# A change to a kernel

A Trainium2 kernel in raw Bass. Each change is traced through the code before it is run; then its result is given, and at the end why.

## The inputs

From the reference program:

~~~python
D_MODEL = 1024
BATCH = 1
SEQ = 1024
DEPTH = 1
POOL_WIDTH = D_MODEL // 2
POOL_WINDOWS = (2, 4, 8, 16)
POOL_GROUP = POOL_WIDTH // len(POOL_WINDOWS)
LRU_WIDTH = D_MODEL - POOL_WIDTH
LRU_HEADS = 8
LRU_HEAD_DIM = LRU_WIDTH // LRU_HEADS
CONV_WIDTH = 4
LRU_C = 8.0
MIX_WIDTH = POOL_WIDTH + LRU_WIDTH
IN_WIDTH = POOL_WIDTH + 2 * LRU_WIDTH
D_FF = ((8 * D_MODEL // 3 + 255) // 256) * 256
EPS = 1e-6
kernel_name = "hymba_pool_rglru_block"
_drawn_inputs = setup_inputs
def setup_inputs(seed: int = 0) -> dict:
    key = jax.random.key(seed)
    ks = jax.random.split(key, 24)
    f32 = jnp.float32
    def nrm(k, shape, fan_in):
        return jax.random.normal(k, shape, f32) * (fan_in ** -0.5)
    def gain(k, shape):
        return 1.0 + 0.05 * jax.random.normal(k, shape, f32)
    x = jax.random.normal(ks[0], (BATCH, SEQ, D_MODEL), f32)
    ln1_g = gain(ks[1], (DEPTH, D_MODEL))
    w_in = nrm(ks[2], (DEPTH, D_MODEL, IN_WIDTH), D_MODEL)
    pool_w = nrm(ks[3], (DEPTH, len(POOL_WINDOWS), POOL_GROUP, POOL_GROUP), POOL_GROUP)
    pool_scale = 1.0 + 0.1 * jax.random.normal(ks[4], (DEPTH, POOL_WIDTH), f32)
    conv_w = nrm(ks[5], (DEPTH, CONV_WIDTH, LRU_WIDTH), CONV_WIDTH)
    conv_b = 0.02 * jax.random.normal(ks[6], (DEPTH, LRU_WIDTH), f32)
    w_a = nrm(ks[7], (DEPTH, LRU_HEADS, LRU_HEAD_DIM, LRU_HEAD_DIM), LRU_HEAD_DIM)
    b_a = 0.02 * jax.random.normal(ks[8], (DEPTH, LRU_WIDTH), f32)
    w_i = nrm(ks[9], (DEPTH, LRU_HEADS, LRU_HEAD_DIM, LRU_HEAD_DIM), LRU_HEAD_DIM)
    b_i = 0.02 * jax.random.normal(ks[10], (DEPTH, LRU_WIDTH), f32)
    u = jax.random.uniform(ks[11], (DEPTH, LRU_WIDTH), f32, minval=0.9, maxval=0.999)
    s = u ** (1.0 / LRU_C)
    lam = jnp.log(s) - jnp.log1p(-s)
    gn_pool_g = gain(ks[12], (DEPTH, POOL_WIDTH))
    gn_lru_g = gain(ks[13], (DEPTH, LRU_WIDTH))
    w_out = nrm(ks[14], (DEPTH, MIX_WIDTH, D_MODEL), MIX_WIDTH)
    ln2_g = gain(ks[15], (DEPTH, D_MODEL))
    w_ffn_gate = nrm(ks[16], (DEPTH, D_MODEL, D_FF), D_MODEL)
    w_ffn_up = nrm(ks[17], (DEPTH, D_MODEL, D_FF), D_MODEL)
    w_ffn_down = nrm(ks[18], (DEPTH, D_FF, D_MODEL), D_FF)
    lnf_g = gain(ks[19], (D_MODEL,))
    return {"x": x, "ln1_g": ln1_g, "w_in": w_in, "pool_w": pool_w, "pool_scale": pool_scale,
            "conv_w": conv_w, "conv_b": conv_b, "w_a": w_a, "b_a": b_a, "w_i": w_i, "b_i": b_i,
            "lam": lam, "gn_pool_g": gn_pool_g, "gn_lru_g": gn_lru_g, "w_out": w_out,
            "ln2_g": ln2_g, "w_ffn_gate": w_ffn_gate, "w_ffn_up": w_ffn_up,
            "w_ffn_down": w_ffn_down, "lnf_g": lnf_g}
def setup_inputs(seed=0):
    import zlib
    import numpy as np
    out = dict(_drawn_inputs(seed))
    spreads = {}
    factors = {'b_a': 21.86, 'b_i': 8.0}
    for name, (base, spread) in spreads.items():
        noise = np.random.default_rng([zlib.crc32(name.encode()), seed]).standard_normal(out[name].shape)
        drawn = base * np.exp(spread * noise) if base else spread * noise
        out[name] = __import__('jax').numpy.asarray(drawn.astype(out[name].dtype))
    for name, factor in factors.items():
        out[name] = (out[name] * factor).astype(out[name].dtype)
    return out
~~~

## The kernel

This version passes the check below. Parts that the changes do not touch are left out, as marked.

~~~python
from contextlib import ExitStack
import concourse.bass as bass
from concourse import mybir
F32 = mybir.dt.float32
F32R = mybir.dt.float32r
ALU = mybir.AluOpType
AX = mybir.AxisListType
ACT = mybir.ActivationFunctionType
P = 128
KIB = 1024
def hymba_pool_rglru_block(nc, x, ln1_g, w_in, pool_w, pool_scale, conv_w, conv_b, w_a, b_a, w_i, b_i,
                           lam, gn_pool_g, gn_lru_g, w_out, ln2_g, w_gate, w_up, w_down, lnf_g, out):
    S, D = x.shape[1], x.shape[2]
    HALF = S // 2
    TT = S // P
    KT = D // P
# ... lines 17 to 23 left out
    KH = KT // 2
    PAD = 16
# ... lines 26 to 38 left out
    with ExitStack() as ctx:
# ... lines 40 to 44 left out
        nT_hi = at("nT_hi", 32, [P, KT, S], F32R)
        nT_lo = at("nT_lo", 64, [P, KT, S], F32R)
        w_raw = at("w_raw", 96, [P, 2, KT, P])
        w_hi = [at(f"w_hi{s}", 104 + 4 * s, [P, KT, P], F32R) for s in range(2)]
        w_lo = [at(f"w_lo{s}", 112 + 4 * s, [P, KT, P], F32R) for s in range(2)]
        xc = [at(f"xc{s}", 120 + 4 * s, [P, S]) for s in range(2)]
        w2_raw = at("w2_raw", 156.25, [P, KT, P])
        w2_hi = at("w2_hi", 160.25, [P, KT, P], F32R)
        w2_lo = at("w2_lo", 164.25, [P, KT, P], F32R)
# ... lines 54 to 85 left out
        gu_raw = [at(f"gu_raw{s}", 96 + 8 * s, [P, 2, KT, P]) for s in range(2)]
# ... lines 87 to 144 left out
        g_rows = at("g_rows", 136.25, [KT, P])
        g_col = at("g_col", 140.25, [P, KT])
# ... lines 147 to 153 left out
        psum = [ctx.enter_context(nc.psum_tensor(f"bank{b}", [P, 512], F32)) for b in range(8)]
        pj, pg, pt = psum[0:4], psum[4:6], psum[6:8]
# ... lines 156 to 174 left out
        w_lo_ok = sem("w_lo_ok")
# ... lines 176 to 181 left out
        n_hi_ok = sem("n_hi_ok")
        w_hi_ok = sem("w_hi_ok")
# ... lines 184 to 210 left out
        n_lo_ok = sem("n_lo_ok")
# ... lines 212 to 264 left out
        def half(i):
            return slice(i * HALF, (i + 1) * HALF)
# ... lines 267 to 283 left out
        CHAIN = {"M1": 0, "M2": 0, "M6": 1, "M7": 1, "M4": 1, "M5": 2, "M3": 2}
        OPENS = ("M1", "M6", "M5")
# ... lines 286 to 308 left out
        def a_block(f, name):
# ... lines 310 to 312 left out
            return {"A11": g[:, 0, 0:KH], "A12": g[:, 0, KH:KT], "A21": g[:, 1, 0:KH], "S3": g[:, 1, 0:KH],
                    "A22": g[:, 1, KH:KT]}[name]
# ... lines 315 to 346 left out
        BATCHES = ((4, 6), (6, TT), (0, 4))
        NB = len(BATCHES)
        X_ORDER = ((6, 7, 4, 5, 0, 1, 2, 3), tuple(range(KT)))
        def xt_bank(i, k):
            return psum[4 + k if k < 4 else ((2, 3, 0, 1), (5, 6, 7, 5))[i][k - 4]]
        def x_count(i, k):
            return KT * i + X_ORDER[i].index(k) + 1
# ... lines 354 to 366 left out
        def w_count(c):
            return c + 2
# ... lines 369 to 378 left out
        def _(sp_q):
            def load_w_in(c):
                if c >= 3:
                    sp_q.wait_ge(w_hi_ok, w_count(w_before(c)))
                    sp_q.wait_ge(w_lo_ok, w_count(w_before(c)))
# ... lines 384 to 422 left out
            for c in range(3, NC_IN):
# ... lines 424 to 426 left out
                elif c in (7, 8):
                    turn(c - 5)
                load_w_in(c)
            for j, q in enumerate(WO_ORDER):
                if j == 0:
                    sp_q.wait_ge(w_hi_ok, w_count(NC_IN - 1))
                    sp_q.wait_ge(w_lo_ok, w_count(NC_IN - 1))
# ... lines 434 to 522 left out
        def _(pool):
            steps = 0
            def step(ins):
                nonlocal steps
                steps += 1
                ins.then_inc(zeroed, 1)
# ... lines 529 to 551 left out
            def nT_lo_a(m):
                pool.wait_ge(raw_ok, 2 * m + 1)
                pool.wait_ge(n_hi_ok, 2 * (TT + m) + 1)
                pool.tensor_tensor(nT_lo[:, 0:KH, cols(m)], raw[0][:, :, cols(m)], f32(nT_hi[:, 0:KH, cols(m)]),
                                   ALU.subtract).then_inc(nlo_a_ok, 1)
            def split_entry(n):
                pool.wait_ge(r_hi_ok, n + 1)
                f, name = ENTRIES[n]
                pool.tensor_tensor(lo_of(n)[:], a_block(f, name), f32(hi_of(n)[:]), ALU.subtract)\
                    .then_inc(r_lo_ok, 1)
            for n in range(2 * TT):
                g, m = n // TT, n % TT
                hi, lo = y_parts(g, m)
                pool.wait_ge(ys_hi_ok, n + 1)
                pool.tensor_tensor(lo, y[g][:, :, cols(m)], f32(hi), ALU.subtract).then_inc(ys_lo_ok, 1)
                if n == 3:
                    add_lru_squares(2)
                if n == 5:
                    add_lru_squares(3)
            for m in range(TT):
                if m == 6:
                    split_entry(4)
                nT_lo_a(m)
                if 1 <= m <= 4:
                    split_entry(m - 1)
            for n in range(5, NE):
                split_entry(n)
        @block.scalar
        def _(act):
            def split_w(c):
                raw_, hi_, _ = w_tiles(c)
                if c == 2:
                    act.wait_ge(w2_in, 16)
                elif c == 1:
                    act.wait_ge(w_in_slot[1], 16)
                else:
                    act.wait_ge(w_in_slot[c % 2], 16 * w_loads(c))
                    act.wait_ge(proj_ok, after(w_before(c)))
                act.copy(hi_, raw_).then_inc(w_hi_ok, 1)
            def split_first(b):
                act.wait_ge(w0_right_in if b else w_in_slot[0], 16)
                k = slice(KH * b, KH * (b + 1))
                act.copy(w_hi[0][:, k], w_raw[:, 0, k]).then_inc(w_hi_ok, 1)
            def x_hi(i, k):
                act.wait_ge(xT_ok, x_count(i, k))
                act.activation(nT_hi[:, k, half(i)], xt_bank(i, k)[:], ACT.Copy, scale=g_col[:, k:k + 1])\
                    .then_inc(n_hi_ok, 1)
            def nT_hi_part(n):
                for b in range(2):
                    act.wait_ge(xT_ok, 2 * n + b + 1)
                    bank = pt_of(n)[b]
                    if n >= TT:
                        act.copy(raw[b][:, :, cols(n % TT)], bank[:].rearrange("p (k n) -> p k n", k=4))\
                            .then_inc(raw_ok, 1)
                    act.copy(nT_hi[:, 4 * b:4 * b + 4, cols(n % TT)],
                             bank[:].rearrange("p (k n) -> p k n", k=4)).then_inc(n_hi_ok, 1)
            def squares(n, t, scratch):
                if sq_pos(n) > 0:
                    act.wait_ge(sq_ok, sq_pos(n))
                src_ = h[:, t, :] if n < TT or n >= 2 * TT else h[:, t, :].rearrange("p (a b) -> p a b", a=KH)
                act.activation(scratch, src_, ACT.Square, accum_out=ssq[:, n:n + 1]).then_inc(sq_ok, 1)
            def norm_sqrt(n, lo, hi):
                act.wait_ge(var_ok, n)
                act.activation(sd[:, lo:hi], var[:, lo:hi], ACT.Sqrt).then_inc(sd_ok, 1)
            def x_squares(t):
                act.wait_ge(x_in[t], 16)
                squares(t, t, sumA[:, PAD:])
            act.dma_start(g_rows[:], ln1_g.rearrange("o (k p) -> (o k) p", p=P)).then_inc(g_rows_in, 16)
            act.wait_ge(consts, 2)
            act.activation(early[:], ones[:], ACT.Sqrt)
            act.wait_ge(gT_ok, 1)
            act.copy(g_col[:], psum[2][:, 0:KT]).then_inc(g_col_ok, 1)
            act.wait_ge(g_col_ok, 1)
            split_first(1)
            for k in X_ORDER[0][0:4]:
                x_hi(0, k)
            split_first(0)
            for k in X_ORDER[0][4:8]:
                x_hi(0, k)
            split_w(1)
            act.wait_ge(consts, NCONST)
            x_squares(4)
            x_squares(5)
            norm_sqrt(1, *BATCHES[0])
            split_w(2)
# ... lines 637 to 648 stand in the diff
            act.wait_ge(abs_ok, 1)
            act.activation(sp[:, 1], sp[:, 0], ACT.Exp, scale=-1.0).then_inc(exp_ok, 1)
            def evacuate(c, i):
                u = position(c, i)
                act.wait_ge(proj_ok, u + 1)
                if i == 0 and c >= 2:
                    if c < POOL0 + 2:
                        act.wait_ge(xc_ok, c - 1)
                    elif c < GATE0 + 2:
                        act.wait_ge(d_ok, c - 1 - POOL0)
                    else:
                        act.wait_ge(lmul_ok, c - 1 - GATE0)
                if i == 0:
                    act.wait_ge(u_first_ok, c + 1)
                if c < POOL0:
                    if i == 0 and c == 0:
                        act.wait_ge(vec_ok, 1)
                    if i == 0 and c >= 2:
                        act.wait_ge(gates_ok, 4 * (c - 1))
                        act.wait_ge(ix_ok, 2 * c - 3)
                    if i == 0:
                        src_ = ub[c % 2][:, padded(0)]
                    else:
                        src_ = pj[u % 4][:]
                        act.copy(ub[c % 2][:, padded(i)], src_)
                    act.activation(xc[c % 2][:, half(i)], src_, ACT.Identity,
                                   bias=v("conv_b", c), scale=v("conv_w", (TAPS - 1) * GT + c)).then_inc(u_ok, 1)
                elif c < GATE0:
                    if i == 1:
                        act.copy(ub[c % 2][:, padded(i)], pj[u % 4][:]).then_inc(u_ok, 1)
                else:
                    src_ = ub[c % 2][:, padded(0)] if i == 0 else pj[u % 4][:]
                    act.activation(ub[c % 2][:, padded(i)], src_, ACT.Gelu_apprx_tanh).then_inc(u_ok, 1)
            def sigmoids(j, i):
                for g, (dst, bias) in enumerate(((rg[:], "b_a"), (ig_ring[j % 2], "b_i"))):
                    n = 4 * j + 2 * i + g
                    act.wait_ge(gates_ok, n + 1)
                    if i == 0 and g == 0 and j > 0:
                        act.wait_ge(a_ok, j)
                    if i == 0 and g == 1 and j > 1:
                        act.wait_ge(scan_ok, j - 1)
                    act.activation(dst[:, half(i)], gate_bank(n)[:], ACT.Sigmoid, bias=v(bias, j)).then_inc(gate_evac, 1)
            def decay(j):
                act.wait_ge(gate_evac, 4 * j + 4)
                if j == 0:
                    act.wait_ge(decay_ok, 2)
                if j > 0:
                    act.wait_ge(ix_ok, 2 * j)
                act.activation(t2, rg[:], ACT.Tanh, scale=sp[:, 6, j:j + 1]).then_inc(t2_ok, 1)
                if j > 0:
                    act.wait_ge(scan_ok, j)
                act.activation(ag[:], rg[:], ACT.Exp, scale=sp[:, 7, j:j + 1]).then_inc(a_ok, 1)
            def root(j):
                act.wait_ge(clamp_ok, j + 1)
                act.activation(t2, t2, ACT.Sqrt).then_inc(sqrt_ok, 1)
            def pool_squares(p):
                for i in range(2):
                    w = 2 * p + i
                    act.wait_ge(poolmm_ok, w + 1)
                    if w == 0:
                        act.wait_ge(a_ok, GT)
                    if w == 2:
                        act.wait_ge(scan_ok, GT)
                    if p >= 2 and i == 0:
                        act.wait_ge(ssum_ok, p - 1)
                    dst = ssum[0] if p == 0 else ssq_next
                    act.activation(dst[:, half(i)], pg[w % 2][:], ACT.Square, scale=v("pool_scale", p))\
                        .then_inc(psq_ok, 1)
            def pool_weights_hi():
                act.wait_ge(small_in, 16 * 5)
                act.wait_ge(rb_ok, 1)
                act.copy(pw_hi[:], pool_ws[:]).then_inc(pw_hi_ok, 1)
            def pool_hi(p):
                act.wait_ge(d_ok, p + 1)
                if p == 3:
                    act.wait_ge(scan_ok, GT)
                act.copy(pd_hi[p][:], xc[p % 2][:]).then_inc(pd_hi_ok, 1)
            def lru_squares(g):
                act.wait_ge(lmul_ok, g + 1)
                if g >= 1:
# ... lines 729 to 731 left out
            def split_wo(q):
# ... lines 733 to 735 left out
                elif q == 1:
                    act.wait_ge(qsum_ok, 2)
                elif q == 2:
# ... lines 739 to 804 left out
            def hi_entry(n):
# ... lines 806 to 808 left out
                else:
# ... lines 810 to 813 left out
                    elif f == 0:
# ... lines 815 to 817 left out
                elif n < 7:
                    act.wait_ge(op_ok, 4 * TT)
                elif n == 7:
                    act.wait_ge(ent_ok, done(4))
                elif n == 8:
# ... lines 823 to 849 left out
            for m in range(TT + 2):
# ... lines 851 to 856 left out
                if m < TT:
                    second_half_squares(m)
                    norm_sqrt(NB + 3 + m, TT + m, TT + m + 1)
# ... lines 860 to 1015 left out
            norm_sqrt(NB + 2 + TT + 1, 2 * TT, 2 * TT + 4)
# ... lines 1017 to 1029 left out
            last_tile_squares(1)
            last_sqrt(3)
            scale_out(7)
            act.wait_ge(fin_act_ok, 7)
            t = FIN_ORDER[7]
            act.dma_start(outf[cols(t), 0:512], h[:, t, 0:512]).then_inc(stored, 16)
        @block.vector
        def _(dve):
            steps = finished = 0
            def step(ins):
                nonlocal steps
                steps += 1
                ins.then_inc(dve_step, 1)
                dve.wait_ge(dve_step, steps)
            def rsqrt(var_, sd_, out_, tmp_, ready=None):
                step(dve.reciprocal(out_, sd_))
                if out_.shape[1] == 1:
                    step(dve.scalar_tensor_tensor(out=tmp_, in0=out_, scalar=var_, in1=out_, op0=ALU.mult, op1=ALU.mult))
                else:
                    step(dve.tensor_tensor(tmp_, out_, out_, ALU.mult))
                    step(dve.tensor_tensor(tmp_, tmp_, var_, ALU.mult))
                step(dve.tensor_scalar(tmp_, tmp_, -0.5, 1.5, ALU.mult, ALU.add))
                if ready is None:
                    step(dve.tensor_tensor(out_, out_, tmp_, ALU.mult))
                else:
                    nonlocal finished
                    finished += 1
                    dve.tensor_tensor(out_, out_, tmp_, ALU.mult).then_inc(ready, 1)
                    dve.wait_ge(ready, finished)
            def variance(lo, hi):
                dve.wait_ge(sq_ok, sq_pos(hi - 1) + 1)
                dve.tensor_scalar(var[:, lo:hi], ssq[:, lo:hi], 1.0 / D, EPS, ALU.mult, ALU.add).then_inc(var_ok, 1)
            def norm_rsqrt(n, lo, hi, ready=None):
                dve.wait_ge(sd_ok, n)
                rsqrt(var[:, lo:hi], sd[:, lo:hi], rstd[:, lo:hi], tmp[:, lo:hi], ready)
            def normalise(n):
                if n >= TT + 2:
                    dve.wait_ge(xT_ok, 2 * (n - 1))
                if n == TT:
                    dve.wait_ge(grow_in, 16)
                    dve.wait_ge(proj_ok, 2 * NC_IN)
                dve.scalar_tensor_tensor(out=xs2[n % 2][:], in0=h[:, n % TT, :], scalar=rstd[:, n:n + 1],
                                         in1=g_row[:], op0=ALU.mult, op1=ALU.mult).then_inc(xs_ok, 1)
            def x_lo(i, k):
                dve.wait_ge(n_hi_ok, x_count(i, k))
                dst = nT_hi[:, k, half(i)]
                dve.scalar_tensor_tensor(out=nT_lo[:, k, half(i)], in0=xt_bank(i, k)[:], scalar=g_col[:, k:k + 1],
                                         in1=f32(dst), op0=ALU.mult, op1=ALU.subtract).then_inc(n_lo_ok, 1)
            def x_scale(t):
                dve.tensor_scalar(xs[t - 4][:], h[:, t, :], rstd[:, t:t + 1], None, ALU.mult).then_inc(xs_ok, 1)
            def split_first(b):
                dve.wait_ge(w_hi_ok, 2 - b)
                k = slice(KH * b, KH * (b + 1))
                dve.tensor_tensor(w_lo[0][:, k], w_raw[:, 0, k], f32(w_hi[0][:, k]), ALU.subtract).then_inc(w_lo_ok, 1)
            def split_w(c):
                raw_, hi_, lo_ = w_tiles(c)
                dve.wait_ge(w_hi_ok, w_count(c))
                dve.tensor_tensor(lo_, raw_, f32(hi_), ALU.subtract).then_inc(w_lo_ok, 1)
            def first_half(c):
                u = position(c, 0)
                dve.wait_ge(proj_ok, u + 1)
                dve.wait_ge(rb_ok, 1)
                if c == 2:
                    dve.wait_ge(xc_ok, 1)
                dve.tensor_tensor(ub[c % 2][:, padded(0)], pj[u % 4][:], rb[:], ALU.mult).then_inc(u_first_ok, 1)
            dve.wait_ge(g_col_ok, 1)
            split_first(1)
            for k in X_ORDER[0][0:4]:
                x_lo(0, k)
            split_first(0)
            for k in X_ORDER[0][4:8]:
                x_lo(0, k)
            split_w(1)
            dve.wait_ge(consts, NCONST)
            variance(*BATCHES[0])
            norm_rsqrt(1, *BATCHES[0])
            x_scale(4)
            x_scale(5)
            split_w(2)
            variance(*BATCHES[1])
# ... lines 1110 to 1118 stand in the diff
                dve.tensor_scalar(diag[:, cols(t)], ident[:], rstd[:, t:t + 1], None, ALU.mult).then_inc(diag_ok, 1)
            for k in range(3, KT):
                x_lo(1, k)
            dve.wait_ge(vec_ok, 1)
            L0 = vec[:, VEC["lam"]:VEC["lam"] + GT]
            dve.scalar_tensor_tensor(out=sp[:, 0], in0=L0, scalar=-1.0, in1=L0, op0=ALU.mult, op1=ALU.max)\
                .then_inc(abs_ok, 1)
            first_half(0)
            first_half(1)
            sp_e, sp_1, sp_2, sp_acc, sp_pos = (sp[:, k] for k in range(1, 6))
            def softplus_first():
                dve.wait_ge(exp_ok, 1)
                step(dve.tensor_scalar(sp_1, sp_e, 2.0, None, ALU.add))
                step(dve.reciprocal(sp_1, sp_1))
                step(dve.tensor_tensor(sp_1, sp_1, sp_e, ALU.mult))
                step(dve.tensor_tensor(sp_2, sp_1, sp_1, ALU.mult))
                step(dve.tensor_scalar(sp_acc, sp_2, 1.0 / 19, None, ALU.mult))
                softplus_terms(17, 9)
            def softplus_terms(first, last):
                for k in range(first, last - 1, -2):
                    step(dve.scalar_tensor_tensor(out=sp_acc, in0=sp_acc, scalar=1.0 / k, in1=sp_2,
                                                  op0=ALU.add, op1=ALU.mult))
            def softplus_last():
                L = vec[:, VEC["lam"]:VEC["lam"] + GT]
                softplus_terms(7, 3)
                step(dve.scalar_tensor_tensor(out=sp_acc, in0=sp_acc, scalar=1.0, in1=sp_1, op0=ALU.add, op1=ALU.mult))
                step(dve.tensor_scalar(sp_pos, L, -1.0, 0.0, ALU.mult, ALU.max))
                step(dve.scalar_tensor_tensor(out=sp_acc, in0=sp_acc, scalar=2.0, in1=sp_pos, op0=ALU.mult, op1=ALU.add))
                dve.tensor_scalar(sp[:, 6], sp_acc, LRU_C / 2, None, ALU.mult).then_inc(decay_ok, 1)
                dve.tensor_scalar(sp[:, 7], sp_acc, -LRU_C, None, ALU.mult).then_inc(decay_ok, 1)
            def convolve(j):
                dve.wait_ge(u_first_ok, j + 1)
                dve.wait_ge(u_ok, u_count(j))
                for k in range(TAPS - 1):
                    off = PAD - (TAPS - 1) + k
                    ins = dve.scalar_tensor_tensor(out=xc[j % 2][:], in0=ub[j % 2][:, off:off + S],
                                                   scalar=v("conv_w", k * GT + j), in1=xc[j % 2][:],
                                                   op0=ALU.mult, op1=ALU.add)
                    if k < TAPS - 2:
                        step(ins)
                ins.then_inc(xc_ok, 1)
            def recur(j):
                dve.wait_ge(t2_ok, j + 1)
                dve.tensor_scalar(t2, t2, 0.0, None, ALU.max).then_inc(clamp_ok, 1)
                dve.wait_ge(gate_evac, 4 * j + 4)
                dve.tensor_tensor(ig_ring[j % 2], ig_ring[j % 2], xc[j % 2][:], ALU.mult).then_inc(ix_ok, 1)
                split_w(j + 4)
                dve.wait_ge(sqrt_ok, j + 1)
                dve.wait_ge(a_ok, j + 1)
                step(dve.scalar_tensor_tensor(out=t2, in0=ag[:], scalar=1.0, in1=t2, op0=ALU.add, op1=ALU.mult))
                dve.wait_ge(ix_ok, 2 * j + 1)
                b = ig_ring[j % 2]
                dve.tensor_tensor(b, b, t2, ALU.mult).then_inc(ix_ok, 1)
            def scan(j):
                b = ig_ring[j % 2]
                dve.wait_ge(ix_ok, 2 * j + 2)
                dve.tensor_tensor_scan(y[1][:, j, :], ag[:], b, 0.0, ALU.mult, ALU.add).then_inc(scan_ok, 1)
            def gate_input(j):
                dve.wait_ge(gate_evac, 4 * j + 4)
                dve.tensor_tensor(ig_ring[j % 2], ig_ring[j % 2], xc[j % 2][:], ALU.mult).then_inc(ix_ok, 1)
            def clamp(j):
                dve.wait_ge(t2_ok, j + 1)
                dve.tensor_scalar(t2, t2, 0.0, None, ALU.max).then_inc(clamp_ok, 1)
            def scan_input(j):
                dve.wait_ge(sqrt_ok, j + 1)
                dve.wait_ge(a_ok, j + 1)
                step(dve.scalar_tensor_tensor(out=t2, in0=ag[:], scalar=1.0, in1=t2, op0=ALU.add, op1=ALU.mult))
                dve.wait_ge(ix_ok, 2 * j + 1)
                b = ig_ring[j % 2]
                dve.tensor_tensor(b, b, t2, ALU.mult).then_inc(ix_ok, 1)
            def pool_weights_lo():
                dve.wait_ge(pw_hi_ok, 1)
                dve.tensor_tensor(pw_lo[:], pool_ws[:], f32(pw_hi[:]), ALU.subtract).then_inc(pw_lo_ok, 1)
            def pool_lo(p):
                dve.wait_ge(pd_hi_ok, p + 1)
                dve.tensor_tensor(pd_lo[p % 2][:], xc[p % 2][:], f32(pd_hi[p][:]), ALU.subtract).then_inc(pd_lo_ok, 1)
            def window_mean(p):
                w, src = WINDOWS[p], ub[p % 2]
                dve.wait_ge(u_first_ok, POOL0 + p + 1)
                dve.wait_ge(u_ok, u_count(POOL0 + p))
# ... lines 1199 to 1201 left out
                late = src[:, PAD - w:PAD - w + S]
                if p == 0:
                    step(dve.tensor_tensor(cur[:, PAD:], src[:, PAD:], src[:, PAD - 1:PAD - 1 + S], ALU.add))
                else:
                    step(dve.tensor_tensor_scan(cur[:, PAD:], src[:, PAD:], late, 0.0, ALU.add, ALU.subtract))
# ... lines 1207 to 1214 left out
            def pool_output(p):
                for i in range(2):
                    w = 2 * p + i
                    dve.wait_ge(psq_ok, w + 1)
                    dve.tensor_scalar(y[0][:, p, half(i)], pg[w % 2][:], v("pool_scale", p), v("gn_pool", p),
# ... lines 1220 to 1236 left out
            def quadrant_matrices():
# ... lines 1238 to 1240 left out
                for m in range(TT):
                    ins = dve.tensor_reduce(own[:, m], ident[:].rearrange("p (b i) -> p b i", b=4), AX.X, ALU.add)
                step(ins)
# ... lines 1244 to 1258 left out
            for c in range(NC_IN):
# ... lines 1260 to 1286 left out
                elif 0 <= c - 2 < GT:
# ... lines 1288 to 1301 left out
                elif c < GATE0:
# ... lines 1303 to 1317 left out
            def add_projection(n):
# ... lines 1319 to 1322 left out
                dve.scalar_tensor_tensor(out=dst, in0=pj[n % 4][:], scalar=grstd[:, g * TT + m:g * TT + m + 1],
# ... lines 1324 to 1339 left out
            def nT_lo_b(m):
                dve.wait_ge(raw_ok, 2 * m + 2)
                dve.wait_ge(n_hi_ok, 2 * (TT + m) + 2)
                dve.tensor_tensor(nT_lo[:, KH:KT, cols(m)], raw[1][:, :, cols(m)], f32(nT_hi[:, KH:KT, cols(m)]),
# ... lines 1344 to 1389 left out
            def weight_sums(f, names):
                g = gu_raw[f % 2]
                a11, a12, a21, a22 = g[:, 0, 0:KH], g[:, 0, KH:KT], g[:, 1, 0:KH], g[:, 1, KH:KT]
# ... lines 1393 to 1457 left out
            for f in range(1, FT):
# ... lines 1459 to 1467 left out
                elif f == 2:
                    hidden_sums(0)
                    weight_sums(3, ("S1",))
                elif f + 1 < FT:
# ... lines 1472 to 1530 left out
            def add_down(pr, m):
# ... lines 1532 to 1541 left out
                bank = psum[(4 if CHAIN[pr] == 1 else 0) + m]
                dve.tensor_tensor(dst, bank[:], dst, ALU.add).then_inc(d_evac, 1)
# ... lines 1544 to 1594 left out
                dve.scalar_tensor_tensor(out=h[:, t, :], in0=h[:, t, :], scalar=rstd[:, n:n + 1], in1=g_row[:],
                                         op0=ALU.mult, op1=ALU.mult).then_inc(fin_ok, 1)
            for s in range(NSTEP):
                if s >= 2:
                    split_h(s)
                    split_dn(s)
                for name, k in DSUM_AT.get(s, ()):
                    down_sum(name, k)
                if s == EARLY - 1:
                    hidden2(FT - 1)
                if s == EARLY + 1:
                    hidden_sums(NP - 1)
                for _ in range(KEEP_AT.get(s, 0)):
                    add_keep()
                if s in ADD_AT:
                    add_down(*ADD_AT[s])
                if 0 <= s - 5 * NP - STEPS < 4:
                    gain_first(s - 5 * NP - STEPS)
                if s == 5 * NP + STEPS + 4:
                    dve.wait_ge(sq_a_ok, 4)
                    dve.tensor_scalar(var_a[:, 0:4], ssq_a[:, 0:4], 1.0 / D, EPS, ALU.mult, ALU.add).then_inc(var_a_ok, 1)
                if s >= NSTEP - 3:
                    gain_whole(s - NSTEP + 3)
            variance(2 * TT, 2 * TT + 4)
            end_rsqrt(NB + 2 + TT + 1, 2 * TT, 2 * TT + 4)
            scale_whole(3)
            add_down("M3", 0)
            last_variance(0)
            last_root(0)
            add_down("M3", 1)
            last_scale(0)
            last_variance(1)
            last_root(1)
            add_down("M3", 2)
            last_scale(1)
            add_last(0)
            last_variance(2)
            last_root(2)
            last_tile_other()
            add_last(1)
            last_scale(2)
            last_variance(3)
            last_root(3)
            last_scale(3)
        @block.tensor
        def _(pe):
            def three_pass(bank, pairs, between=()):
                n = len(pairs)
                for k, (s_hi, s_lo, m_hi, m_lo) in enumerate(pairs):
                    pe.matmul(bank, s_lo, m_hi, start=(k == 0), stop=False)
                    pe.matmul(bank, s_hi, m_lo, start=False, stop=False)
                    ins = pe.matmul(bank, s_hi, m_hi, start=False, stop=(k == n - 1))
                    if k in between:
                        between[k]()
                return ins
            def first_transposes(t):
                pe.wait_ge(x_in[t], 16)
                for k in X_ORDER[0]:
                    if t == 0 and k == 4:
                        pe.wait_ge(g_col_ok, 1)
                    ins = pe.transpose(xt_bank(0, k)[:, cols(t)], h[:, t, cols(k)], ident[:])
                    if t == 3:
                        ins.then_inc(xT_ok, 1)
            def second_transposes(t, ks):
                pe.wait_ge(xs_ok, t - 3)
                for k in ks:
                    if k >= 4 and t == 4:
                        pe.wait_ge(n_lo_ok, x_count(1, k - 3))
                    ins = pe.transpose(xt_bank(1, k)[:, cols(t - 4)], xs[t - 4][:, cols(k)], ident[:])
                    if t == TT - 1:
                        ins.then_inc(xT_ok, 1)
            def transposes(n, xs):
                pe.wait_ge(xs_ok, n - 3)
                for b in range(2):
                    if n == TT:
                        pe.wait_ge(var_ok, NB + 2)
                    if n > TT:
                        pe.wait_ge(n_hi_ok, 2 * (n - 1) + b + 1)
                    for k in range(4):
                        ins = pe.transpose(pt_of(n)[b][:, cols(k)], xs[n % 2][:, cols(4 * b + k)], ident[:])
# ... lines 1675 to 1681 stand in the diff
                    if i_ == 0:
                        pe.wait_ge(u_first_ok, c_ + 1)
                    else:
                        pe.wait_ge(u_ok, u_count(c_))
# ... lines 1686 to 1702 stand in the diff
                if i == 0:
                    pe.wait_ge(xc_ok, j + 1)
                    pe.wait_ge(turned_in, 32 * (j + 1))
                if n == 0:
                    pe.wait_ge(small_in, 16 * 5)
                    pe.wait_ge(rb_ok, 1)
                if j > 0 and i == 0:
                    pe.wait_ge(gate_evac, 4 * j)
                for b in range(2):
                    for g in range(2):
                        src = xc[j % 2] if b == g else xc_turned
                        ins = pe.matmul(gate_bank(n + g)[heads(b), :], gate_w[heads(g), j, heads(b)], src[heads(g), half(i)],
                                        start=True, stop=True)
                        if b == 1:
                            ins.then_inc(gates_ok, 1)
            def pool_product(p):
                pe.wait_ge(pw_lo_ok, 1)
                pe.wait_ge(pd_lo_ok, p + 1)
                for i in range(2):
                    w = 2 * p + i
                    if p == 0:
                        pe.wait_ge(gate_evac, 4 * GT - 1 + i)
                    else:
                        pe.wait_ge(pool_y, w - 1)
                    three_pass(pg[w % 2][:], [(pw_hi[:, p], pw_lo[:, p], pd_hi[p][:, half(i)],
                                               pd_lo[p % 2][:, half(i)])]).then_inc(poolmm_ok, 1)
            def group_sums(g):
                pe.wait_ge(qsum_ok, g + 1)
                pe.matmul(pt[g][:, 0:4 * TT], add_quads[:], qsum[g][:], start=True, stop=True).then_inc(ss_ok, 1)
            def project_out(n):
                q, m = OUT[n]
                hi, lo = y_parts(q // 2, m)
                if q in (0, 2):
                    pe.wait_ge(ys_lo_ok, TT * (q // 2) + m + 1)
                if m == 0:
                    pe.wait_ge(wo_lo_ok, 4 if q >= 2 else q + 1)
                if n < 4:
                    c_, i_ = UNITS[2 * NC_IN - 4 + n]
                    if i_ == 0:
                        pe.wait_ge(u_first_ok, c_ + 1)
                    else:
                        pe.wait_ge(u_ok, u_count(c_))
                else:
                    pe.wait_ge(op_evac, n - 3)
                three_pass(pj[n % 4][:], [(hi[:, k], lo[:, k], wo_hi[q][:, k], wo_low(q, k))
                                          for k in range(GT)]).then_inc(op_ok, 1)
            pe.wait_ge(consts, 1)
            pe.wait_ge(g_rows_in, 16)
            pe.transpose(psum[2][:, 0:KT], g_rows[:], ident[0:KT, 0:KT]).then_inc(gT_ok, 1)
            for t in range(4):
                first_transposes(t)
            project(0, 0)
            project(1, 0)
            def first_ks(lo, hi):
                for t in range(4, TT):
                    second_transposes(t, range(lo, hi))
            def vector_rows():
                pe.wait_ge(rows_in, 16 * 8)
                pe.transpose(psum[3][:, 0:NROWS], vrows[0:NROWS, :], ident[0:NROWS, 0:NROWS]).then_inc(vT_ok, 1)
            project(2, 0, {1: vector_rows, 3: lambda: first_ks(0, 2), 5: lambda: first_ks(2, 4)})
            def broadcast_roots():
                pe.wait_ge(diag_ok, 4)
                pe.matmul(pg[0][:], ones_sq[:], diag[:], start=True, stop=True).then_inc(bcast_ok, 1)
            project(0, 1, {0: lambda: first_ks(4, 5), 1: lambda: first_ks(5, 6), 2: lambda: first_ks(6, 7),
                           3: lambda: first_ks(7, 8), 4: broadcast_roots})
            project(1, 1)
            for c in range(2, NC_IN):
                if c > 2:
                    project(c, 0)
                if 0 <= c - POOL0 - 2 < GT:
                    pool_product(c - POOL0 - 2)
                if c == NC_IN - 1:
                    group_sums(0)
                project(c, 1)
                if 0 <= c - 2 < GT:
                    quartered_gates(c - 2, 0)
                    quartered_gates(c - 2, 1)
            for n in range(4 * TT):
                project_out(n)
                if n == 4:
# ... lines 1783 to 1786 left out
            def product(bank, pairs, opens, closes):
                n = len(pairs)
                for j, (s_hi, s_lo, m_hi, m_lo) in enumerate(pairs):
                    pe.matmul(bank, s_lo, m_hi, start=(opens and j == 0), stop=False, skip_group_check=True)
                    pe.matmul(bank, s_hi, m_lo, start=False, stop=False, skip_group_check=True)
                    ins = pe.matmul(bank, s_hi, m_hi, start=False, stop=(closes and j == n - 1),
                                    skip_group_check=True)
                return ins
            def b_block(name, k):
                if name[0] == "T":
                    tile, j, b, t = T_AT[name]
                    return tile[:, k, half(j)], T_lo[b][:, k, half(t)]
                kk, t = (int(name[1]) - 1) * KH + k, int(name[2]) - 1
                return nT_hi[:, kk, half(t)], nT_lo[:, kk, half(t)]
# ... lines 1801 to 1803 left out
            def gate_up_product(f, pr):
# ... lines 1805 to 1813 left out
                if pr == "M6" and f >= 2:
                    if f == 2:
                        pe.wait_ge(hid1_ok, 1)
                    elif f == 3:
# ... lines 1818 to 1820 left out
                if pr == "M5" and f >= 2:
                    if f == 2:
                        pe.wait_ge(silu2_ok, 1)
                    elif f == 3:
# ... lines 1825 to 1827 left out
                if f == 1 and pr in ("M5", "M7"):
                    pe.wait_ge(n_hi_ok, 4 * TT)
# ... lines 1830 to 1842 left out
            for t in range(2):
# ... lines 1844 to 1848 left out
                for w in range(2):
                    for kh in range(2):
# ... lines 1851 to 1857 left out
                        ins = product(psum[2 * t + w][:], [(*weight_tile(n, k), *b_block(f"B{kh + 1}{t + 1}", k))
                                                           for k in range(KH)], kh == 0, kh == 1)
                        if t == 1:
                            ins.then_inc(ent_ok, 1)
                    if t == 0:
                        ins.then_inc(f0_ok, 1)
# ... lines 1864 to 1870 left out
            for i, pr in enumerate(PRODUCTS):
                set_ = 4 if CHAIN[pr] == 1 else 0
                for k in range(NP):
# ... lines 1874 to 1878 left out
                    for m in range(4):
# ... lines 1880 to 1894 left out
                        ins = product(psum[set_ + m][:], [down_pair(s, m)], pr in OPENS and k == 0,
                                      pr in ("M2", "M4") and k == NP - 1)
                    ins.then_inc(step_ok, 1)
# ... lines 1898 to 1925 left out
~~~

## The check

Each version is built for the chip and then run in the instruction-level simulator with its race detector on. The run must end, and the outputs must be finite and agree with the reference within bounds. A version can fail by a data race, a semaphore race, a deadlock, NaN or inf, wrong values, a read of memory that it has not written, or a refusal by the build. The simulator fills memory that was never written with NaN and refuses most reads of bytes that still belong to an earlier tile.

## Change 1, to the kernel above

~~~diff
--- before.py
+++ after.py
@@ -637,12 +637,15 @@
             x_squares(6)
             x_squares(7)
             norm_sqrt(2, *BATCHES[1])
-            for t in range(4):
+            for t in range(3):
                 x_squares(t)
-            norm_sqrt(3, *BATCHES[2])
             act.wait_ge(vT_ok, 1)
             act.copy(vec[:, 0:NROWS], psum[3][:, 0:NROWS]).then_inc(vec_ok, 1)
-            for k in range(KT):
+            x_hi(1, 0)
+            x_hi(1, 1)
+            x_squares(3)
+            norm_sqrt(3, *BATCHES[2])
+            for k in range(2, KT):
                 x_hi(1, k)
             act.wait_ge(bcast_ok, 1)
             act.copy(rb[:], pg[0][:]).then_inc(rb_ok, 1)
@@ -1110,9 +1113,9 @@
             norm_rsqrt(2, *BATCHES[1])
             x_scale(6)
             x_scale(7)
-            variance(*BATCHES[2])
             x_lo(1, 0)
             x_lo(1, 1)
+            variance(*BATCHES[2])
             norm_rsqrt(3, *BATCHES[2])
             x_lo(1, 2)
             for t in range(4):
@@ -1675,7 +1678,9 @@
                     ins.then_inc(xT_ok, 1)
             def project(c, i, between=()):
                 u = position(c, i)
-                if i == 0 and c > 0:
+                if (c, i) == (1, 0):
+                    pe.wait_ge(w_hi_ok, w_count(1))
+                elif i == 0 and c > 1:
                     pe.wait_ge(w_lo_ok, w_count(c))
                 if u >= 4:
                     c_, i_ = UNITS[u - 4]
@@ -1686,17 +1691,28 @@
                 if (c, i) == (0, 1):
                     pe.wait_ge(vec_ok, 1)
                 _, hi_, lo_ = w_tiles(c)
+                bank = pj[u % 4][:]
+                late = (c, i) == (1, 0)
                 for n, k in enumerate(X_ORDER[i]):
                     n_hi, n_lo = nT_hi[:, k, half(i)], nT_lo[:, k, half(i)]
                     if (c, i) == (0, 0) and n in (0, 4):
+                        pe.wait_ge(w_hi_ok, 1 + n // 4)
+                    if c == 0:
+                        pe.wait_ge(n_hi_ok, x_count(i, k))
+                    pe.matmul(bank, hi_[:, k], n_hi, start=(n == 0), stop=False)
+                    if (c, i) == (0, 0) and n in (0, 4):
                         pe.wait_ge(w_lo_ok, 1 + n // 4)
+                    if not late:
+                        pe.matmul(bank, lo_[:, k], n_hi, start=False, stop=False)
                     if c == 0:
                         pe.wait_ge(n_lo_ok, x_count(i, k))
-                    pe.matmul(pj[u % 4][:], hi_[:, k], n_lo, start=(n == 0), stop=False)
-                    pe.matmul(pj[u % 4][:], lo_[:, k], n_hi, start=False, stop=False)
-                    ins = pe.matmul(pj[u % 4][:], hi_[:, k], n_hi, start=False, stop=(n == KT - 1))
+                    ins = pe.matmul(bank, hi_[:, k], n_lo, start=False, stop=(not late and n == KT - 1))
                     if n in between:
                         between[n]()
+                if late:
+                    pe.wait_ge(w_lo_ok, w_count(1))
+                    for k in range(KT):
+                        ins = pe.matmul(bank, lo_[:, k], nT_hi[:, k, half(0)], start=False, stop=(k == KT - 1))
                 ins.then_inc(proj_ok, 1)
             def quartered_gates(j, i):
                 n = 4 * j + 2 * i
~~~

### Trace

1. The diff, in order.
- ACT hunk: `x_squares(3)` and `norm_sqrt(3, ...)` move behind the `vec` copy and behind `x_hi(1, 0)` and `x_hi(1, 1)`. It touches psum[3], psum[4], psum[5], `nT_hi`, `ssq`, `sd`, `vT_ok`, `vec_ok`, `xT_ok`, `n_hi_ok`, `sq_ok`, `var_ok`.
- DVE hunk: `variance(*BATCHES[2])` moves behind `x_lo(1, 0)` and `x_lo(1, 1)`. It touches `var`, `nT_lo`, `n_lo_ok`, `var_ok`.
- PE entry of `project`: unit (1, 0) waits on `w_hi_ok` rather than `w_lo_ok`.
- PE loop: the three passes become hi·hi, lo·hi, hi·n_lo. New waits on `w_hi_ok` and `n_hi_ok` come first, and `n_lo_ok` comes only before the third pass. `start=True` moves to hi·hi.
- PE tail: unit (1, 0) runs its eight w_lo matmuls at the end.

2. ACT and DVE order: can they lock? ACT's `act.wait_ge(vT_ok, 1)` is met by `vector_rows`, called in project(2, 0) at n=1. Project(2, 0) needs `w_lo_ok` at w_count(2)=4. DVE gives two from `split_first`, one from `split_w(1)` and one from `split_w(2)`, and `split_w(2)` stands before the moved lines. `x_hi(1, 0)` needs `xT_ok` >= 8*1+0+1 = 9. PE reaches that in `first_ks(0, 2)` at n=3, with `xs_ok` up to 4, and `x_scale(7)` stands before `x_lo(1, 0)`. `x_scale(7)` needs `sd_ok` 2, from `norm_sqrt(2)`, which precedes everything moved on ACT. No cycle is found.

3. Batch 2 statistics. `variance(0, 4)` waits for `sq_ok` at `sq_pos(3)+1`. ACT issues `x_squares(3)` after `x_hi(1, 1)`, which needs `xT_ok` 10. PE issues both transpose groups in `first_ks(0, 2)` with no wait on DVE, since `k >= 4` is false there. DVE's `x_lo(1, 1)` needs `n_hi_ok` 10, which ACT gives before `x_squares(3)`. `norm_sqrt(3)` then needs `var_ok` 3, given by the moved variance after `x_lo(1, 1)`. The order of squares remains 4, 5, 6, 7, 0, 1, 2, 3, so the `sq_ok` chain is unchanged. This closes.

4. The later transposes: `second_transposes(4, ...)` for k=4 waits `n_lo_ok` >= x_count(1, 1) = 10. DVE gives eight for half 0 and then two from `x_lo(1, 0)` and `x_lo(1, 1)`, before it stops for the variance. Those transposes write psum[5], whose k=1 contents have been read by then. `broadcast_roots` waits on `diag_ok`, which comes after `norm_rsqrt(3)` and needs nothing behind it in PE order. Closed.

5. Weights of unit (1, 0). `w_hi_ok` counts two from ACT's `split_first` and a third from `split_w(1)`. w_count(1)=3 therefore covers `w_hi[1]`. The tail waits `w_lo_ok` >= 3, given by DVE's `split_w(1)`. Only the first matmul has `start=True`, the last has `stop=True`, and `proj_ok` rides on it. All 24 products remain. Its `nT_hi` and `nT_lo` reads are of half 0, complete after unit (0, 0), whose last trip waits `n_lo_ok` 8. Closed.

6. Weights of unit (0, 0). X_ORDER[0] is (6, 7, 4, 5, 0, 1, 2, 3). At n=0 the hi pass reads `w_hi[0][:, 6]`, in the half written by `split_first(1)`, which is `w_hi_ok` 1. At n=4 it reads k=0, from `split_first(0)`, count 2. The `w_lo_ok` waits of 1 and 2 precede the lo pass. Closed.

7. The output bank of unit (0, 0). Which bank is written, and who still reads it? `proj_ok` is compared with u + 1 in `first_half`, and PE issues units (0,0), (1,0), (2,0), (0,1), so the first issued is u=0 and `pj[0]` is psum[0]. This fits (0, 1), which waits for `vec_ok` because it takes psum[3].
`xt_bank(0, 6)` has k-4=2, so it takes index 2 of (2, 3, 0, 1): psum[0] as well. So psum[0] holds transposed block 6 of x.
Two engines read that bank: ACT in `x_hi(0, 6)` (`xt_bank(i, k)[:]`, then `n_hi_ok` to 1), and DVE in `x_lo(0, 6)`, with `in0=xt_bank(i, k)[:]`, then `n_lo_ok` to 1.

8. The first trip before the change: PE waited `n_lo_ok` >= x_count(0, 6) = 1 before any matmul into psum[0]. That increment is on the DVE read itself, so both reads were over.
The first trip after the change: PE waits `w_hi_ok` >= 1, then `n_hi_ok` >= 1, then issues `pe.matmul(bank, hi_[:, k], n_hi, start=(n == 0), ...)` over all 512 columns of psum[0]. The `n_lo_ok` wait stands after this matmul, and even the `w_lo_ok` >= 1 wait stands after it.

9. Does another edge order the DVE read before that write? DVE's `x_lo(0, 6)` itself starts on `dve.wait_ge(n_hi_ok, 1)`, the same increment that releases PE. PE's earlier waits are `consts`, `g_rows_in`, `x_in`, `g_col_ok`; none comes after `x_lo`. `if u >= 4` does not apply. The `project` body is printed whole, so no wait is hidden. The read and the write are therefore unordered on every schedule. The Trainium skill's PSUM page says a TensorE write and a VectorE read of one bank and quadrant at once collide with wrong data. The overwrite would also destroy block 6 before `nT_lo` is formed.

10. The other banks. Unit (1, 0) writes psum[1], which held block 7; its DVE read is complete, since PE waited `n_lo_ok` 8 in unit (0, 0). Unit (2, 0) uses psum[2] (block 4), the same. `vector_rows` in psum[3] (block 5), the same. Unit (0, 1) takes psum[3] after `vec_ok`; within it, trips read psum[5..7] through ACT and DVE only, not psum[3]. These close.

11. Weighing: the reorderings on ACT and DVE hold, and the late pass of unit (1, 0) holds. The one fault is the opening matmul of unit (0, 0) into psum[0] while `x_lo(0, 6)` on DVE still reads it, released by the same `n_hi_ok` value. It comes early and does not depend on timing, because no edge exists. The race detector should report it before any output is compared.

Verdict before the run: it fails with a data race (chance of passing: 4 in 100).

### Result

The version failed with a data race.

~~~text
PsumBankConflict: PSUM bank conflict (core 0): PE WRITE(bank0) and the earlier DVE READ(bank0) both use PSUM bank 0, partitions 0-31, and nothing orders them: the earlier instruction is DVE instruction #2 and engine PE is only synchronized with DVE instructions through #0.
Prior Instruction I-2766 : DVE TensorScalarPtr wait:S[n_hi_ok]>=1 out=[dt.float32r@nT_lo_51_set+6144:[[8192, 128], [1, 512]]] in=[dt.float32@bank0_set:[[512, 128], [1, 512]], dt.float32@g_col_235_set+6:[[8, 128], [1, 1]], dt.float32@nT_hi_50_set+6144:[[8192, 128], [1, 512]]] op0=AluOpType.mult reverse0=False op1=AluOpType.subtract reverse1=False apply_transpose=False is_tensor_scalar_addr=False is_scalar_tensor_tensor=True is_tensor_tensor_scan=False negate_second_output=False  update:S[n_lo_ok]++1
Current Instruction I-4769 :  PE Matmult wait:S[n_hi_ok]>=1 out=[dt.float32@bank0_set:[[512, 128], [1, 512]]] in=[dt.float32r@nT_hi_50_set+6144:[[8192, 128], [1, 512]], dt.float32r@w_hi0_53_set+768:[[1024, 128], [1, 128]]] start_tensor_calc=True stop_tensor_calc=False tile_size=(128, 128) tile_position=(0, 0) 
~~~

## Trying a fix

Step 9 found this fault. The message pairs DVE's `x_lo(0, 6)` read of bank0 with PE's matmul of `w_hi0` into bank0; both wait for `n_hi_ok` >= 1. The repair must make unit (0, 0) wait for `n_lo_ok` 1 before its opening write.

~~~diff
--- before.py
+++ after.py
@@ -1694,4 +1694,6 @@
                 bank = pj[u % 4][:]
                 late = (c, i) == (1, 0)
+                if u == 0:
+                    pe.wait_ge(n_lo_ok, x_count(0, 6))
                 for n, k in enumerate(X_ORDER[i]):
                     n_hi, n_lo = nT_hi[:, k, half(i)], nT_lo[:, k, half(i)]
~~~

`x_count(0, 6)` is 1, and that increment rides on the DVE read of bank 0, so the read ends before the overwrite. It needs only `split_first(1)` and the first `x_hi`, neither of which waits for unit (0, 0), so no deadlock arises. Banks 1, 2 and 3 are first written by projections after `n_lo_ok` 8. The new pass order and late pass keep all products. A second fault in left-out lines is the remaining risk. Chance of passing: 91 in 100.

The patched version passed the check.

The pass confirms that the wait orders DVE's read before the opening write; the patched version was not run on a chip. The patch cures the fault and keeps every hunk, though no run tested a hunk alone. It gives up some overlap: the opening hi·hi matmul can no longer run beside DVE's `split_first(1)` and `x_lo(0, 6)`, nor the lo·hi matmul after it beside `x_lo(0, 6)`. At n=0 the waits for `w_hi_ok`, `n_hi_ok` and `w_lo_ok` now add no order.

## Why change 1 failed

A TensorE write and a VectorE access of one bank and quadrant must be ordered; the rule is in the message and on the PSUM page of the Trainium skill. Before the change, `pe.wait_ge(n_lo_ok, x_count(i, k))` stood before every first-trip matmul and so guarded the bank as well as the operand. That page gives `PSUM_COLLISION` and wrong reads, so a chip run in which the two overlap would be harmed (not run).

The trace in hindsight. The forecast before the run was right, and by the real cause. Steps 7 to 9 decided it. The message's bank 0 also fits u = 0 for unit (0, 0), which step 7 inferred because `position` and `UNITS` are left out.

Step 10 is false in "trips read psum[5..7] through ACT and DVE only": `xt_bank(1, 0)` is psum[4], so the banks of unit (0, 1) are psum[4] to psum[7]. Its conclusion stands, as psum[3] is not among them.

Step 3 is false in "with no wait on DVE": `second_transposes` begins with `pe.wait_ge(xs_ok, t - 3)`, and DVE's `x_scale` raises `xs_ok`. Its conclusion stands, because all four `x_scale` calls come before `x_lo(1, 0)` and the moved variance in DVE order.

The pass of the patched version, which keeps the ACT and DVE moves and the late pass of unit (1, 0), agrees with the conclusions of steps 2 to 5 in the simulator.

To carry over. When matmul passes are reordered so that a wait moves behind the group's first matmul, check whether that wait also guarded the output bank: list every other engine that may still read or write the bank and find the increment that ends each access.
